# A change to a kernel

A Trainium2 kernel in Tile for eight cores. Each change is traced through the code before it is run; then its result is given, and at the end why.

## The inputs

From the reference program:

~~~python
D_MODEL = 2048
BATCH = 1
SEQ = 256
DEPTH = 2
DEC_BATCH = 1
DEC_SEQ = 512
PAST_LEN = 128
HEAD_DIM = 64
N_HEADS_TOTAL = D_MODEL // HEAD_DIM
H_C = N_HEADS_TOTAL // 4
H_A = (N_HEADS_TOTAL - H_C) // 2
H_B = N_HEADS_TOTAL - H_C - H_A
KV_A = H_A // 4
KV_B = H_B // 4
KV_C = H_C // 4
C_PATTERNS = ((128, 1), (512, 4), (2048, 16))
N_C_GROUPS = len(C_PATTERNS)
D_MIX = (H_A + H_B + H_C) * HEAD_DIM
BLOCK = 128
WIN_A = 128
GRID_W = 64
ROPE_THETA = 10000.0
T5_BUCKETS = 32
T5_MAX_DISTANCE = 1024
N_BIAS_HEADS = H_A + N_C_GROUPS * H_C
RMS_EPS = 1e-6
NEG_INF = -1e30
SPLIT_SIZES = (
    H_A * HEAD_DIM, KV_A * HEAD_DIM, KV_A * HEAD_DIM, H_A * HEAD_DIM,
    H_B * HEAD_DIM, KV_B * HEAD_DIM, KV_B * HEAD_DIM, H_B * HEAD_DIM,
    N_C_GROUPS * H_C * HEAD_DIM, N_C_GROUPS * KV_C * HEAD_DIM, N_C_GROUPS * KV_C * HEAD_DIM, H_C * HEAD_DIM,
)
D_IN_PROJ = sum(SPLIT_SIZES)
kernel_name = "hybrid_parallel_group_encoder"
_drawn_inputs = setup_float32
def setup_float32(seed: int = 0) -> dict:
    key = jax.random.key(0)
    ks = jax.random.split(key, 13)
    f32 = jnp.float32
    return {
        "x_prompt": jax.random.normal(ks[0], (BATCH, SEQ, D_MODEL), f32),
        "x_sample": jax.random.normal(ks[1], (DEC_BATCH, DEC_SEQ, D_MODEL), f32),
        "ln_g": 1.0 + 0.05 * jax.random.normal(ks[2], (DEPTH, D_MODEL), f32),
        "w_in": jax.random.normal(ks[3], (DEPTH, D_MODEL, D_IN_PROJ), f32) * D_MODEL ** -0.5,
        "q_norm_a": 1.0 + 0.05 * jax.random.normal(ks[4], (DEPTH, HEAD_DIM), f32),
        "k_norm_a": 1.0 + 0.05 * jax.random.normal(ks[5], (DEPTH, HEAD_DIM), f32),
        "sink_a": 0.5 * jax.random.normal(ks[6], (DEPTH, H_A), f32),
        "q_norm_b": 1.0 + 0.05 * jax.random.normal(ks[7], (DEPTH, HEAD_DIM), f32),
        "k_norm_b": 1.0 + 0.05 * jax.random.normal(ks[8], (DEPTH, HEAD_DIM), f32),
        "q_norm_c": 1.0 + 0.05 * jax.random.normal(ks[9], (DEPTH, HEAD_DIM), f32),
        "k_norm_c": 1.0 + 0.05 * jax.random.normal(ks[10], (DEPTH, HEAD_DIM), f32),
        "rel_bias": 0.1 * jax.random.normal(ks[11], (T5_BUCKETS, N_BIAS_HEADS), f32),
        "w_out": jax.random.normal(ks[12], (DEPTH, D_MIX, D_MODEL), f32) * D_MIX ** -0.5,
    }
def setup_float32(seed=0):
    import zlib
    import numpy as np
    out = dict(_drawn_inputs(seed))
    spreads = {}
    factors = {'ln_g': 6.004,
     'q_norm_a': 8.0,
     'k_norm_a': 8.0,
     'sink_a': 8.0,
     'q_norm_b': 8.0,
     'k_norm_b': 8.0,
     'q_norm_c': 8.0,
     'k_norm_c': 8.0,
     'rel_bias': 8.0}
    for name, (base, spread) in spreads.items():
        noise = np.random.default_rng([zlib.crc32(name.encode()), seed]).standard_normal(out[name].shape)
        drawn = base * np.exp(spread * noise) if base else spread * noise
        out[name] = jnp.asarray(drawn.astype(out[name].dtype))
    for name, factor in factors.items():
        out[name] = (out[name] * factor).astype(out[name].dtype)
    return out
def setup_inputs():
    return {k: jnp.asarray(v).astype(jnp.bfloat16) for k, v in setup_float32(0).items()}
~~~

## The kernel

This version passes the check below. Parts that the changes do not touch are left out, as marked.

~~~python
import contextlib
import math
import numpy as np
import ml_dtypes
import concourse.bass as bass
from concourse import mybir
dt = mybir.dt
ALU = mybir.AluOpType
ACTF = mybir.ActivationFunctionType
AX = mybir.AxisListType
F32, F32R, F16, BF = dt.float32, dt.float32r, dt.float16, dt.bfloat16
ALL = [list(range(8))]
EPS = 1e-6
NEG = -1e30
TOK = 768
NCH = 16
S_U2 = 1.0 / 64.0
S_MIX = 1.0 / 16.0
WT = 33
NW = 2 * WT + 1
# ... lines 21 to 36 left out
def _consts():
# ... lines 38 to 68 left out
    fl = np.zeros((8, 128, 8), np.float32)
    for pid in range(8):
        a = 1.0 if pid < 4 else 0.0
        j = pid // 2
        fl[pid, :, 0] = a
        fl[pid, :, 1] = 1 - a
        fl[pid, :, 2] = NEG * (1 - a)
# ... lines 76 to 83 stand in the diff
    bo = np.zeros((128, 128), np.float32)
    bo[:64, :64] = 1 / 64
    bo[64:, 64:] = 1 / 64
    c["bones"] = bo
    return c
def kernel(tc, ins, outs):
    nc = tc.nc
    pid = nc.partition_id()
# ... lines 92 to 94 left out
    rem = within(pid - hi * 4, 0, 3)
# ... lines 96 to 99 left out
    cst = {k: nc.inline_tensor(v, name="cst_" + k) for k, v in _consts().items()}
    cst = {k: (v.ap() if hasattr(v, "ap") and callable(v.ap) else v) for k, v in cst.items()}
    SB = tc.tile_pool(name="sb", bufs=1)
    UP = tc.tile_pool(name="up", bufs=1)
    ST = tc.tile_pool(name="st", bufs=1)
    WK = tc.tile_pool(name="wk", bufs=2)
    PB = tc.tile_pool(name="pb", bufs=5, space=bass.MemoryType.PSUM)
    PX = tc.tile_pool(name="px", bufs=3, space=bass.MemoryType.PSUM)
    DR = tc.tile_pool(name="dr", bufs=1, space=bass.MemoryType.DRAM)
    with SB as sb, UP as up, WK as wk, PB as pb, PX as px, DR as dr, contextlib.ExitStack() as es_:
        st = es_.enter_context(ST)
        nc.scalar.preload_act_table_set("natural_log_exp_and_others")
        id32 = sb.tile([128, 128], F32, name="id32", tag="id32")
        nc.sync.dma_start(out=id32[:], in_=cst["ident"][:, :])
        id16 = sb.tile([128, 128], F16, name="id16", tag="id16")
# ... lines 115 to 122 left out
        for c in range(2):
            t = st.tile([128, 6, 1024], BF, name="xn", tag="xn", bufs=2)
            for b in range(2):
                nc.scalar.dma_start(out=t[b * 64:b * 64 + 64, 0:2, :], in_=XR[0][b][:, :, c * 1024:(c + 1) * 1024])
# ... lines 127 to 140 stand in the diff
        nc.sync.dma_start(out=ohg[:], in_=cst["ohg"][:, :])
        jf = sb.tile([128, 128], BF, name="jf", tag="jf")
        nc.sync.dma_start(out=jf[:], in_=cst["flip"][:, :])
# ... lines 144 to 146 left out
        for i, n in enumerate(("k_norm_a", "k_norm_b", "k_norm_c", "q_norm_a", "q_norm_b", "q_norm_c")):
            nc.gpsimd.dma_start(out=nt[2 * i:2 * i + 2, :].rearrange("l (d p) -> l d p", d=2), in_=ins[n][:, :].unsqueeze(1).to_broadcast([2, 2, 64]))
        nc.gpsimd.dma_start(out=nt[12:14, :], in_=ins["ln_g"][1][bass.ds(pid * 256, 256)].rearrange("(t p) -> t p", p=128))
        pg = px.tile([128, 16], BF, name="pg", tag="aux")
# ... lines 151 to 171 stand in the diff
            for k in range(4):
                kt = c * 4 + k
                ps = px.tile([128, TOK], BF, name="pst", tag="aux")
# ... lines 175 to 180 left out
            for b in range(6):
                junk = wk.tile([128, 512], BF, name="junk", tag="rr")
                if b % 3 == 1:
# ... lines 184 to 189 stand in the diff
            koff = 768 + 1920 * jj + 4608 * hi - 1856 * cj
            voff = 960 + 1920 * jj + 4800 * hi - 1856 * cj
            ko = [within(koff + 64 * x + 64 * x * hi, 0, 6592) for x in range(3)]
            vo = [within(voff + 64 * x + 64 * x * hi, 0, 6592) for x in range(3)]
            qo = ab_base + 192 * rem
            qc = [3840 + 512 * g + 64 * pid for g in range(3)]
# ... lines 196 to 213 left out
            wo = sb.tile([128, 8, 2, 256], BF, name=f"wo{l}", tag="wo")
# ... lines 215 to 220 left out
        TABS = []
        def load_tables():
# ... lines 223 to 231 left out
            tp = sb.tile([128, 28, 64], BF, name="tabp", tag="tabp")
            tg = sb.tile([128, 4, 128], BF, name="tg", tag="tg")
            nc.sync.dma_start(out=tg[:], in_=win(7168 + 256, 128, 4, 128))
            tgp = sb.tile([128, 5, 64], BF, name="tgp", tag="tgp")
            for rl in range(2):
                ps_ = slice((1 - rl) * 64, (1 - rl) * 64 + 64)
# ... lines 238 to 243 stand in the diff
        ones32 = sb.tile([128, 128], F32, name="ones32", tag="ones32")
        nc.vector.memset(ones32[:], 1.0)
# ... lines 246 to 248 left out
        nc.vector.tensor_scalar(out=ones_s[:], in0=ones32[:], scalar1=1.0 / (16 * 2048), scalar2=None, op0=ALU.mult)
        pn = px.tile([128, 14], BF, name="pn", tag="aux")
# ... lines 251 to 278 stand in the diff
            t3 = wk.tile([128, 3], F32, name="t3", tag="tiny3")
            for i, n in enumerate(("ka", "kb", "kc")):
                nc.vector.tensor_scalar(out=t3[:, i:i + 1], in0=nv[n], scalar1=flags[:, 3 + i:4 + i], scalar2=None, op0=ALU.mult)
# ... lines 282 to 285 left out
        def rope_tables(l):
            D = F32 if l == 0 else F16
            m = 1 if l == 0 else 2
            out = []
            for nm, N, gains in (("k", 384, kgain[l]), ("q", TOK, qgain[l])):
                for cs, g in (("cos", 0), ("sin", 1)):
                    if nm == "q" and cs == "sin":
                        P = 64
                    else:
                        P = 128
                    b = wk.tile([128, TOK], F32, name="rtb", tag="w768")
                    if nm == "k":
                        nc.scalar.dma_start(out=b[:, :N], in_=cst[cs][bass.ds(kty, 1), :, bass.ds(half * 384, 384)].rearrange("o p t -> (o p) t"))
                    else:
                        nc.scalar.dma_start(out=b[0:64, :], in_=cst[cs][bass.ds(hi, 1), 0:64, :].rearrange("o p t -> (o p) t"))
# ... lines 301 to 307 stand in the diff
            eb = sb.tile([1, TOK], F32R, name="epsb", tag="epsb")
            epb = sb.tile([128, 1], F32, name="epb", tag="epb")
            nc.vector.memset(epb[:], EPS * s * s)
            rb = sb.tile([128, TOK], F32, name="rb", tag="rb")
# ... lines 312 to 319 left out
            dg = wk.tile([128, 6, 128], F32R, name="dg", tag="sqr")
# ... lines 321 to 330 left out
        late = es_.enter_context(tc.tile_pool(name="late", bufs=1, reuse_waits="tile"))
        xres = sb.tile([128, 2, TOK], F32, name="xres", tag="xres")
        def load_res():
# ... lines 334 to 338 left out
            for t in range(2):
                ps = px.tile([128, TOK], BF, name="pst", tag="aux")
# ... lines 341 to 355 stand in the diff
                lw = lambda kt: wt[:, kt, :]
            if dyn:
# ... lines 358 to 396 stand in the diff
            KD = F32 if l == 0 else F16
            QD = F32R if l == 0 else F16
            ckg, skg, cqg, sqg = rts
            kA = sb.tile([128, 384], KD, name=f"kA{l}", tag="kA")
            kB = sb.tile([64, 384], KD, name=f"kB{l}", tag="kB")
# ... lines 402 to 417 stand in the diff
                nc.tensor.transpose(pv[:, b, 0:128], vA[:, b * 128:(b + 1) * 128], id16[:])
                nc.tensor.transpose(pv[:, b, 128:192], vB[64:128, b * 128:(b + 1) * 128], id16[64:128, 64:128])
# ... lines 420 to 422 left out
            with tc.collective(replica_groups=ALL, shared_outs=[kd[:], vall[:]], sems=1) as cc:
                (sm,) = cc.sems
                n = cc.remote_dma_broadcast_einops(kd[:, 0:128, :], kA[:], remote_sem=sm, repeat="R p c -> S R p c")
# ... lines 426 to 444 stand in the diff
                nc.scalar.activation(out=ge[:], in_=gc[:], func=ACTF.Exp, scale=-1.0)
# ... lines 446 to 455 stand in the diff
                t, p0 = kt[i % 3], (i // 3) * 64
                dst = (t[p0:p0 + 64, :].bitcast(F32) if l == 0 else t[p0:p0 + 64, :]).rearrange("p (h t) -> p h t", h=2)
# ... lines 458 to 461 left out
                nc.sync.dma_start(out=dst, in_=kd[bass.ds(sd, 2), bass.ds(x64, 64), :].rearrange("h r t -> r h t"))
                for h_ in range(2):
# ... lines 464 to 581 stand in the diff
        pall = wk.tile([128, TOK], F32, name="pall", tag="w768")
        with tc.collective(replica_groups=ALL, shared_outs=[u2[:], pall[:]], sems=2) as cc:
            ns = []
            for pi, (c0, c1, mx_) in enumerate(((256, TOK, "mixS"), (0, 256, "mixP"))):
                N = c1 - c0
                u2l = late.tile([128, 2, N], F16, name=f"u2l{pi}", tag=mx_)
                sqs = []
                for t in range(2):
                    acc = pb.tile([128, 512], F32, name="acc", tag="sc")
# ... lines 591 to 601 stand in the diff
                nc.vector.tensor_copy(out=part[:, :N], in_=ps[0:16, :N])
                n = cc.remote_dma_broadcast_einops(u2[:, :, :, c0:c1], u2l[:], remote_sem=cc.sems[pi], repeat="R p a t -> S p R a t")
                n += cc.remote_dma_broadcast_einops(pall[:, c0:c1], part[:, :N], remote_sem=cc.sems[pi], repeat="R p c -> S (R p) c")
                ns.append((n, c0, c1))
            for pi, (n, c0, c1) in enumerate(ns):
                cc.wait_inc(cc.sems[pi], n, acquire=[u2[:, :, :, c0:c1], pall[:, c0:c1]])
# ... lines 608 to 616 left out
        wo, mall = layer(1, u2[:].rearrange("p r a t -> p (r a) t"), weights1, stats1, rts1)
# ... lines 618 to 620 left out
        with tc.collective(replica_groups=ALL, shared_outs=[oall[:]], sems=6) as cc:
            ns = []
            for b in (2, 3, 4, 5, 0, 1):
# ... lines 624 to 632 left out
                n = cc.remote_dma_broadcast_einops(oall[:, :, b, :], xf[:, b, :], remote_sem=cc.sems[b], repeat="R p c -> S p R c")
                ns.append((b, n))
            for b, n in ns:
                cc.wait_inc(cc.sems[b], n, acquire=[oall[:, :, b, :]])
# ... lines 637 to 642 left out
~~~

## The check

Each version is built for the chip and then run in the instruction-level simulator with its race detector on. The run must end, and the outputs must be finite and agree with the reference within bounds. A version can fail by a data race, a semaphore race, a deadlock, NaN or inf, wrong values, a read of memory that it has not written, or a refusal by the build. The simulator fills memory that was never written with NaN and refuses most reads of bytes that still belong to an earlier tile. Tile gives a tile its slot at its first write; tiles of one tag take their slots in the order in which the code first writes them, while other ready work may be reordered; a deadlock over slots is found when the kernel is built.

## Change 1, to the kernel above

~~~diff
--- before.py
+++ after.py
@@ -76,8 +76,9 @@
         fl[pid, :, 3] = 1.0 if j == 0 else 0.0
         fl[pid, :, 4] = 1.0 if j == 1 else 0.0
         fl[pid, :, 5] = 1.0 if j >= 2 else 0.0
-        fl[pid, :, 6] = NEG
-        fl[pid, 0:3, 6] = NEG * a
+        fl[pid, :, 6] = -NEG
+        fl[pid, 0:3, 6] = -NEG * a
+        fl[pid, :, 7] = -a
     c["flags"] = fl
     c["ident"] = np.eye(128, dtype=np.float32)
     c["flip"] = np.eye(128, dtype=np.float32)[::-1].astype(ml_dtypes.bfloat16)
@@ -127,14 +128,14 @@
             for d in range(2):
                 nc.sync.dma_start(out=t[:, 2:6, d * 512:(d + 1) * 512], in_=XR[1][:, :, c * 1024 + d * 512:c * 1024 + (d + 1) * 512])
             xn += [t[:, :, 0:512], t[:, :, 512:1024]]
+        flags = sb.tile([128, 8], F32, name="flags", tag="flags")
+        nc.gpsimd.dma_start(out=flags[:], in_=cst["flags"][bass.ds(pid, 1), :, :].rearrange("o p f -> (o p) f"))
         rbs = sb.tile([34, 6], BF, name="rbs", tag="rbs")
         nc.gpsimd.dma_start(out=rbs[32:34, :], in_=cst["neg"][:, :])
         with nc.allow_non_contiguous_dma(reason="small"):
             nc.gpsimd.dma_start(out=rbs[0:32, 0:3], in_=ins["rel_bias"][:, bass.ds(rem * 3, 3)])
             for g in range(3):
                 nc.gpsimd.dma_start(out=rbs[0:32, 3 + g:4 + g], in_=ins["rel_bias"][:, bass.ds(12 + 8 * g + pid, 1)])
-        flags = sb.tile([128, 8], F32, name="flags", tag="flags")
-        nc.sync.dma_start(out=flags[:], in_=cst["flags"][bass.ds(pid, 1), :, :].rearrange("o p f -> (o p) f"))
         oh = sb.tile([34, 7 * NW], BF, name="oh", tag="kA")
         nc.sync.dma_start(out=oh[:], in_=cst["oh"][:, :])
         ohg = sb.tile([34, 385], BF, name="ohg", tag="kB")
@@ -151,21 +152,6 @@
         nc.tensor.transpose(pg[:], glr[:], idb[0:16, 0:16])
         glf = sb.tile([128, NCH], F32, name="glf", tag="glf")
         nc.vector.tensor_copy(out=glf[:], in_=pg[:])
-        rbf = sb.tile([34, 6], BF, name="rbf", tag="rbf")
-        nc.vector.tensor_scalar(out=rbf[:, 0:3], in0=rbs[:, 0:3], scalar1=flags[0:34, 0:1], scalar2=None, op0=ALU.mult)
-        nc.vector.tensor_copy(out=rbf[:, 3:6], in_=rbs[:, 3:6])
-        ln = sb.tile([4, 7, 256], BF, name="ln", tag="tabp")
-        nc.vector.tensor_scalar(out=ln[:], in0=id32[0:4, 0:1].unsqueeze(2).to_broadcast([4, 7, 256]), scalar1=0.0, scalar2=flags[0:4, 6:7], op0=ALU.mult, op1=ALU.add)
-        gln = sb.tile([2, 6, 256], BF, name="gln", tag="rb")
-        nc.vector.memset(gln[:], NEG)
-        pl = px.tile([4, 7 * NW], F32, name="pl", tag="aux")
-        nc.tensor.matmul(pl[:], rbf[:, 0:4], oh[:], start=True, stop=True)
-        nc.vector.tensor_copy(out=ln[:, :, 127 - WT:128 + WT], in_=pl[:].rearrange("p (d t) -> p d t", t=NW))
-        pl2 = px.tile([2, 385], F32, name="pl2", tag="aux")
-        nc.tensor.matmul(pl2[:], rbf[:, 4:6], ohg[:], start=True, stop=True)
-        nc.vector.tensor_copy(out=gln[:, 1, 63:192], in_=pl2[:, 0:129])
-        nc.vector.tensor_copy(out=gln[:, 4, :], in_=pl2[:, 129:385])
-        LD = dr.tile([4 * 1792 + 1536 + 512], BF, name="lines", tag="lines")
         u1 = up.tile([128, NCH, TOK], F32R, name="u1", tag="u1", offset=0)
         ms4 = sb.tile([128, 6, 4], F32, name="ms4", tag="ms4")
         for c in range(4):
@@ -184,6 +170,21 @@
                     nc.vector.tensor_tensor_reduce(out=junk[:], in0=xn[c][:, b, :], in1=xn[c][:, b, :], scale=1.0, scalar=0.0, op0=ALU.mult, op1=ALU.add, accum_out=ms4[:, b, c:c + 1])
                 else:
                     nc.scalar.activation(out=junk[:], in_=xn[c][:, b, :], func=ACTF.Square, accum_out=ms4[:, b, c:c + 1])
+        rbf = sb.tile([34, 6], BF, name="rbf", tag="rbf")
+        nc.vector.tensor_scalar(out=rbf[:, 0:3], in0=rbs[:, 0:3], scalar1=flags[0:34, 7:8], scalar2=None, op0=ALU.mult)
+        nc.vector.tensor_scalar(out=rbf[:, 3:6], in0=rbs[:, 3:6], scalar1=-1.0, scalar2=None, op0=ALU.mult)
+        ln = sb.tile([4, 7, 256], BF, name="ln", tag="tabp")
+        nc.gpsimd.tensor_scalar(out=ln[:], in0=id32[0:4, 0:1].unsqueeze(2).to_broadcast([4, 7, 256]), scalar1=0.0, scalar2=flags[0:4, 6:7], op0=ALU.mult, op1=ALU.add)
+        gln = sb.tile([2, 6, 256], BF, name="gln", tag="rb")
+        nc.gpsimd.memset(gln[:], -NEG)
+        pl = px.tile([4, 7 * NW], F32, name="pl", tag="aux")
+        nc.tensor.matmul(pl[:], rbf[:, 0:4], oh[:], start=True, stop=True)
+        nc.vector.tensor_copy(out=ln[:, :, 127 - WT:128 + WT], in_=pl[:].rearrange("p (d t) -> p d t", t=NW))
+        pl2 = px.tile([2, 385], F32, name="pl2", tag="aux")
+        nc.tensor.matmul(pl2[:], rbf[:, 4:6], ohg[:], start=True, stop=True)
+        nc.vector.tensor_copy(out=gln[:, 1, 63:192], in_=pl2[:, 0:129])
+        nc.vector.tensor_copy(out=gln[:, 4, :], in_=pl2[:, 129:385])
+        LD = dr.tile([4 * 1792 + 1536 + 512], BF, name="lines", tag="lines")
         w_in, w_out = ins["w_in"], ins["w_out"]
         def load_w(l, hook=None):
             W = w_in[l].rearrange("(t p) c -> p t c", p=128)
@@ -238,6 +239,20 @@
                 nc.sync.dma_start(out=tp[ps_, :, :], in_=win((1 - rl) * 256 + 64, 64, 28, 64))
                 nc.sync.dma_start(out=tgp[ps_, :, :], in_=win(7168 + (1 - rl) * 256 + 64, 64, 5, 64))
             TABS.extend([tab, tp, tg, tgp])
+        def unflip():
+            n = 0
+            for t in TABS:
+                v = t[:].rearrange("p a b -> p (a b)")
+                L = v.shape[1]
+                for a in range(0, L, 512):
+                    b = min(L, a + 512)
+                    ps = px.tile([128, 512], F32, name="uf", tag="aux")
+                    nc.tensor.matmul(ps[:, :b - a], jf[:], v[:, a:b], start=True, stop=True)
+                    if n % 2 == 0:
+                        nc.scalar.copy(out=v[:, a:b], in_=ps[:, :b - a])
+                    else:
+                        nc.vector.tensor_copy(out=v[:, a:b], in_=ps[:, :b - a])
+                    n += 1
         weights = load_w(0, load_tables)
         bones = sb.tile([128, 128], F32R, name="bones", tag="bones")
         nc.vector.tensor_copy(out=bones[:], in_=bo32[:])
@@ -251,28 +266,30 @@
         nc.tensor.transpose(pn[:], nt[:], idb[0:14, 0:14])
         nvf = sb.tile([128, 14], F32, name="nvf", tag="nvf")
         nc.vector.tensor_copy(out=nvf[:], in_=pn[:])
-        with nc.allow_non_contiguous_dma(reason="small"):
-            sinks = []
-            for l in range(2):
-                sk = sb.tile([128, 3], BF, name=f"skb{l}", tag=f"skb{l}")
-                nc.gpsimd.dma_start(out=sk[:], in_=ins["sink_a"][l:l + 1, bass.ds(rem * 3, 3)].to_broadcast([128, 3]))
-                s2 = sb.tile([128, 3], F32, name=f"sk{l}", tag=f"sk{l}")
-                nc.vector.tensor_scalar(out=s2[:], in0=sk[:], scalar1=flags[:, 0:1], scalar2=flags[:, 2:3], op0=ALU.mult, op1=ALU.add)
-                s3 = sb.tile([128, 3], F32, name=f"nsk{l}", tag=f"nsk{l}")
-                nc.vector.tensor_scalar(out=s3[:], in0=s2[:], scalar1=-1.0, scalar2=None, op0=ALU.mult)
-                sinks.append((s2, s3))
-        gl2f = sb.tile([128, 2], F32, name="gl2f", tag="gl2f")
-        nc.vector.tensor_scalar(out=gl2f[:], in0=nvf[:, 12:14], scalar1=S_U2, scalar2=None, op0=ALU.mult)
+        def load_sinks():
+            with nc.allow_non_contiguous_dma(reason="small"):
+                for l in range(2):
+                    sk = sb.tile([128, 3], BF, name=f"skb{l}", tag=f"skb{l}")
+                    nc.gpsimd.dma_start(out=sk[:], in_=ins["sink_a"][l:l + 1, bass.ds(rem * 3, 3)].to_broadcast([128, 3]))
+                    s2 = sb.tile([128, 3], F32, name=f"sk{l}", tag=f"sk{l}")
+                    nc.vector.tensor_scalar(out=s2[:], in0=sk[:], scalar1=flags[:, 0:1], scalar2=flags[:, 2:3], op0=ALU.mult, op1=ALU.add)
+                    s3 = sb.tile([128, 3], F32, name=f"nsk{l}", tag=f"nsk{l}")
+                    nc.vector.tensor_scalar(out=s3[:], in0=s2[:], scalar1=-1.0, scalar2=None, op0=ALU.mult)
+                    sinks.append((s2, s3))
+            gl2f = sb.tile([128, 2], F32, name="gl2f", tag="gl2f")
+            nc.vector.tensor_scalar(out=gl2f[:], in0=nvf[:, 12:14], scalar1=S_U2, scalar2=None, op0=ALU.mult)
+            return gl2f
+        sinks = []
         SWAP = [(i + 16) % 32 for i in range(32)]
         qgain, kgain = [], []
         for l in range(2):
             nv = {n: nvf[:, 2 * i + l:2 * i + l + 1] for i, n in enumerate(("ka", "kb", "kc", "qa", "qb", "qc"))}
             ga = sb.tile([128, 2], F32, name=f"qg{l}", tag=f"qg{l}")
             t1 = wk.tile([128, 2], F32, name="t1", tag="tiny")
-            nc.vector.tensor_scalar(out=t1[0:64, 0:1], in0=nv["qa"][0:64], scalar1=flags[0:64, 0:1], scalar2=0.125, op0=ALU.mult, op1=ALU.mult)
-            nc.vector.tensor_scalar(out=t1[0:64, 1:2], in0=nv["qb"][0:64], scalar1=flags[0:64, 1:2], scalar2=0.125, op0=ALU.mult, op1=ALU.mult)
+            nc.vector.tensor_scalar(out=t1[0:64, 0:1], in0=nv["qa"][0:64], scalar1=flags[0:64, 0:1], scalar2=-0.125, op0=ALU.mult, op1=ALU.mult)
+            nc.vector.tensor_scalar(out=t1[0:64, 1:2], in0=nv["qb"][0:64], scalar1=flags[0:64, 1:2], scalar2=-0.125, op0=ALU.mult, op1=ALU.mult)
             nc.vector.tensor_tensor(out=ga[0:64, 0:1], in0=t1[0:64, 0:1], in1=t1[0:64, 1:2], op=ALU.add)
-            nc.vector.tensor_scalar(out=ga[64:128, 0:1], in0=nv["qc"][64:128], scalar1=0.125, scalar2=None, op0=ALU.mult)
+            nc.vector.tensor_scalar(out=ga[64:128, 0:1], in0=nv["qc"][64:128], scalar1=-0.125, scalar2=None, op0=ALU.mult)
             nc.vector.stream_shuffle(out=ga[:, 1:2], in_=ga[:, 0:1], mask=SWAP)
             qgain.append(ga)
             ka = sb.tile([128, 2], F32, name=f"kg{l}", tag=f"kg{l}")
@@ -301,7 +318,7 @@
                         if cs == "cos":
                             nc.scalar.dma_start(out=b[64:128, :], in_=cst[cs][0, 64:128, :])
                     t = sb.tile([128, m * N], D, name=f"rt{nm}{cs}{l}", tag=f"rt{nm}{cs}")
-                    nc.gpsimd.tensor_scalar(out=t[:P, 0:N], in0=b[:P, :N], scalar1=gains[:P, g:g + 1], scalar2=None, op0=ALU.mult)
+                    nc.scalar.activation(out=t[:P, 0:N], in_=b[:P, :N], func=ACTF.Copy, scale=gains[:P, g:g + 1])
                     out.append(t)
             return out
         def stats(pss, s):
@@ -341,15 +358,12 @@
                 for b in range(6):
                     nc.tensor.transpose(ps[:, b * 128:(b + 1) * 128], xo[:, b, t * 128:(t + 1) * 128], idb[:])
                 nc.vector.tensor_copy(out=xres[:, t, :], in_=ps[:])
-        cast_rr = [0]
         def proj(l, wt, u, dyn):
             if l == 0:
                 wr = []
                 for q in range(4):
                     t = wk.tile([128, 4, 128], F32R, name="wr", tag="wr", bufs=5)
-                    eng = (nc.gpsimd, nc.vector)[cast_rr[0] % 2]
-                    cast_rr[0] += 1
-                    eng.tensor_copy(out=t[:], in_=wt[:, q * 4:q * 4 + 4, :])
+                    nc.gpsimd.tensor_copy(out=t[:], in_=wt[:, q * 4:q * 4 + 4, :])
                     wr.append(t)
                 lw = lambda kt: wr[kt // 4][:, kt % 4, :]
             else:
@@ -358,39 +372,55 @@
                 acc = pb.tile([128, 512], F32, name="acc", tag="sc")
                 for kt in range(NCH):
                     nc.tensor.matmul(acc[:, 0:384], lw(kt), u[:, kt, bass.ds(half * 384, 384)], start=kt == 0, stop=kt == NCH - 1)
-                return [(acc[:, 0:384], 0, 384)]
-            out = []
+                yield (acc[:, 0:384], 0, 384)
+                return
             for a, b in ((256, TOK), (0, 256)):
                 acc = pb.tile([128, 512], F32, name="acc", tag="sc")
-                out.append((acc[:, :b - a], a, b))
-            for kt in range(NCH):
-                for acc, a, b in out:
-                    nc.tensor.matmul(acc, lw(kt), u[:, kt, a:b], start=kt == 0, stop=kt == NCH - 1)
-            return out
-        def normed(l, acc, N, ebrow, cosg, sing, dst, P):
+                for kt in range(NCH):
+                    nc.tensor.matmul(acc[:, :b - a], lw(kt), u[:, kt, a:b], start=kt == 0, stop=kt == NCH - 1)
+                    if kt in ((5, 10) if a else (7,)):
+                        yield None
+                yield (acc[:, :b - a], a, b)
+        def drain(g):
+            for _ in g:
+                pass
+        def normed_g(l, pieces, N, ebrow, cosg, sing, dst, P, extra=None):
             RD = F32 if l == 0 else F16
             sq = wk.tile([128, TOK], F32R, name="sq", tag="sqr")
             raw = wk.tile([128, TOK], RD, name="raw", tag="w768")
-            for ps, a, b in acc:
-                nc.scalar.activation(out=sq[:, a:b], in_=ps, func=ACTF.Square)
-                nc.scalar.copy(out=raw[:, a:b], in_=ps)
             r = wk.tile([128, TOK], F32, name="r", tag="rr")
-            for _, a, b in acc:
+            def ssq(a, b):
                 ps = px.tile([128, 512], F32, name="pss", tag="aux")
                 nc.tensor.matmul(ps[:, :b - a], bones[:], sq[:, a:b], start=True, stop=False)
                 nc.tensor.matmul(ps[:, :b - a], onesr[0:1, :], ebrow(a, b), start=False, stop=True)
                 nc.scalar.activation(out=r[:, a:b], in_=ps[:, :b - a], func=ACTF.Ln)
+            pend = None
+            for piece in pieces:
+                if pend is not None:
+                    ssq(*pend)
+                    pend = None
+                if piece is not None:
+                    ps, a, b = piece
+                    nc.scalar.activation(out=sq[:, a:b], in_=ps, func=ACTF.Square)
+                    nc.scalar.copy(out=raw[:, a:b], in_=ps)
+                    pend = (a, b)
+                yield
+            if extra is not None:
+                extra(raw)
+            ssq(*pend)
             r2 = r if l == 0 else wk.tile([128, TOK], F16, name="r2", tag="rr")
-            nc.scalar.activation(out=r2[:, :N], in_=r[:, :N], func=ACTF.Exp, scale=-0.5)
             t1 = wk.tile([128, TOK], RD, name="t1q", tag="w768")
             (nc.gpsimd if l == 0 else nc.vector).tensor_tensor(out=t1[:, :N], in0=raw[:, :N], in1=cosg[:, :N], op=ALU.mult)
             sh = wk.tile([128, TOK], RD, name="sh", tag="sqr")
             nc.vector.stream_shuffle(out=sh[:P, :N], in_=raw[:P, :N], mask=SWAP)
             nc.vector.tensor_tensor(out=sh[:P, :N], in0=sh[:P, :N], in1=sing[:P, :N], op=ALU.mult)
             nc.vector.tensor_tensor(out=t1[:P, :N], in0=t1[:P, :N], in1=sh[:P, :N], op=ALU.add)
+            nc.scalar.activation(out=r2[:, :N], in_=r[:, :N], func=ACTF.Exp, scale=-0.5)
             D = dst.shape[0]
             nc.vector.tensor_tensor(out=dst, in0=t1[:D, :N], in1=r2[:D, :N], op=ALU.mult)
-            return raw
+            yield
+        gl2f_ = []
+        TPC = []
         def layer(l, u, weights, get_stats, rts):
             wts, wo = weights
             hsl = bass.ds(half * 384, 384)
@@ -402,16 +432,15 @@
             vA = sb.tile([128, 384], F16, name=f"vA{l}", tag="vA")
             vB = sb.tile([128, 384], F16, name=f"vB{l}", tag="vB")
             ebk = lambda a, b: eb[0:1, hsl]
-            acc = proj(l, wts[0], u, True)
+            acc0 = next(proj(l, wts[0], u, True))
             eb, rb = get_stats()
             rbk = wk.tile([128, 384], F32, name="rbk", tag="rbk", bufs=1)
             nc.gpsimd.tensor_copy(out=rbk[:], in_=rb[:, hsl])
-            normed(l, acc, 384, ebk, ckg, skg, kA[:], 128)
-            acc = proj(l, wts[1], u, True)
-            raw = normed(l, acc, 384, ebk, ckg, skg, kB[:], 64)
-            nc.vector.tensor_tensor(out=vB[64:128, :], in0=raw[64:128, 0:384], in1=rbk[64:128, :], op=ALU.mult)
-            acc = proj(l, wts[2], u, True)
-            nc.vector.tensor_tensor(out=vA[:], in0=acc[0][0], in1=rbk[:], op=ALU.mult)
+            drain(normed_g(l, iter([acc0]), 384, ebk, ckg, skg, kA[:], 128))
+            drain(normed_g(l, proj(l, wts[1], u, True), 384, ebk, ckg, skg, kB[:], 64,
+                           extra=lambda raw: nc.vector.tensor_tensor(out=vB[64:128, :], in0=raw[64:128, 0:384], in1=rbk[64:128, :], op=ALU.mult)))
+            acc = next(proj(l, wts[2], u, True))
+            nc.vector.tensor_tensor(out=vA[:], in0=acc[0], in1=rbk[:], op=ALU.mult)
             vs = sb.tile([128, 3, 192], F16, name=f"vs{l}", tag="vs")
             pv = px.tile([128, 3, 192], F16, name="pv", tag="aux")
             for b in range(3):
@@ -426,19 +455,18 @@
                 n += cc.remote_dma_broadcast_einops(kd[:, 128:192, :], kB[:], remote_sem=sm, repeat="R p c -> S R p c")
                 n += cc.remote_dma_broadcast_einops(vall[:], vs[:].rearrange("p a b -> p (a b)"), remote_sem=sm, repeat="R p c -> S p R c")
                 cc.wait_inc(sm, n, acquire=[kd[:], vall[:]])
-            qt, sg = [], []
             ebq = lambda a, b: eb[0:1, a:b]
+            qt = [late.tile([128, TOK], QD, name=f"qt{i}_{l}", tag=f"qt{i}") for i in range(3)]
+            sg = [late.tile([128, TOK], F16, name=f"sg{i}_{l}", tag=f"sg{i}") for i in range(2)]
             def do_q(i):
-                t = late.tile([128, TOK], QD, name=f"qt{i}_{l}", tag=f"qt{i}")
-                acc = proj(l, wts[3 + i], u, False)
-                normed(l, acc, TOK, ebq, cqg, sqg, t[:], 64)
-                qt.append(t)
+                return normed_g(l, proj(l, wts[3 + i], u, False), TOK, ebq, cqg, sqg, qt[i][:], 64)
             def do_g(i):
-                acc = proj(l, wts[6 + i], u, False)
-                t = late.tile([128, TOK], F16, name=f"sg{i}_{l}", tag=f"sg{i}")
                 gr = wk.tile([128, TOK], F16, name="gr", tag="w768")
-                for ps, a, b in acc:
-                    nc.vector.tensor_tensor(out=gr[:, a:b], in0=ps, in1=rb[:, a:b], op=ALU.mult)
+                for piece in proj(l, wts[6 + i], u, False):
+                    if piece is not None:
+                        ps, a, b = piece
+                        nc.vector.tensor_tensor(out=gr[:, a:b], in0=ps, in1=rb[:, a:b], op=ALU.mult)
+                    yield
                 gc = wk.tile([128, TOK], F16, name="gc", tag="w768")
                 nc.vector.tensor_scalar(out=gc[:], in0=gr[:], scalar1=-40.0, scalar2=None, op0=ALU.max)
                 ge = wk.tile([128, TOK], F32, name="ge", tag="rr")
@@ -446,10 +474,10 @@
                 nc.scalar.activation(out=ge[:], in_=ge[:], func=ACTF.Ln, bias=1.0)
                 gs = wk.tile([128, TOK], F16, name="gs", tag="rr")
                 nc.scalar.activation(out=gs[:], in_=ge[:], func=ACTF.Exp, scale=-1.0)
-                nc.vector.tensor_tensor(out=t[:], in0=gr[:], in1=gs[:], op=ALU.mult)
-                sg.append(t)
-            do_q(0)
-            do_g(0)
+                nc.vector.tensor_tensor(out=sg[i][:], in0=gr[:], in1=gs[:], op=ALU.mult)
+                yield
+            drain(do_q(0))
+            drain(do_g(0))
             kt = [late.tile([128, TOK], QD, name=f"kt{i}_{l}", tag=f"kt{i}") for i in range(3)]
             V = late.tile([128, 6, 6, 64], F16, name=f"V{l}", tag="V")
             for i in (0, 3, 1, 4, 2, 5):
@@ -464,118 +492,161 @@
                     vsrc = vall[:, bass.ds(sd + h_, 1), :].rearrange("p o (b c) -> p (o b) c", c=192)
                     nc.gpsimd.tensor_copy(out=V[:, h_ * 3:h_ * 3 + 3, i, :], in_=vsrc[:, :, bass.ds(x64, 64)])
             if l == 0:
+                gl2f_.append(load_sinks())
+                unflip()
                 load_res()
+            drain(do_q(1))
             ev = [0]
             tab, tabp, tg, tgp = TABS
-            def unit(nq, pw, strips, nkb, vmap, ph, mt, qc0, snk, mix):
-                Q = nq * 128
-                p = wk.tile([128, 1024], F16, name="p", tag="p", bufs=3)
-                ng = sum(len(st_[1]) for st_ in strips)
-                one = ng == nq
-                mx = wk.tile([128, 2], F32, name="mx", tag="mx", bufs=6)
-                nm = mx if (one and snk is None) else wk.tile([128, 2], F32, name="nm", tag="nm", bufs=6)
-                den = wk.tile([128, 2], F32, name="den", tag="den", bufs=6)
-                exps = []
-                gi = 0
-                for mms, groups in strips:
-                    s = pb.tile([128, 512], F32, name="s", tag="sc")
-                    for c0, n, qb, i, ks, bias in mms:
-                        p0 = (i // 3) * 64
-                        o = s[:, c0:c0 + n]
-                        nc.tensor.matmul(o, qt[i % 3][p0:p0 + 64, qb * 128:qb * 128 + 128], kt[i % 3][p0:p0 + 64, ks:ks + n], start=True, stop=False)
-                        nc.tensor.matmul(o, jf[:], bias, start=False, stop=True)
-                    gn = len(groups)
-                    w = groups[0][2]
-                    c0 = groups[0][1]
-                    if gn == 2:
-                        nc.vector.reduce_max(out=mx[:, gi:gi + 2], in_=s[:, 0:2 * w].rearrange("p (g w) -> p g w", w=w), axis=AX.X, negate=True)
-                    else:
-                        nc.vector.reduce_max(out=mx[:, gi:gi + 1], in_=s[:, c0:c0 + w], axis=AX.X, negate=True)
-                    if one and snk is not None:
-                        nc.vector.tensor_scalar(out=nm[:, gi:gi + gn], in0=mx[:, gi:gi + gn], scalar1=snk[1], scalar2=None, op0=ALU.min)
-                    for jq, c0, w, pc in groups:
-                        exps.append((s, jq, c0, w, pc, gi))
-                        gi += 1
-                if not one:
-                    nc.vector.tensor_tensor(out=nm[:, 0:1], in0=mx[:, 0:1], in1=mx[:, 1:2], op=ALU.min)
-                es = None
-                if snk is not None:
-                    es = wk.tile([128, 2], F32, name="es", tag="es", bufs=6)
-                for s, jq, c0, w, pc, g in exps:
-                    if snk is not None and g == 0 and len(strips) == 1:
-                        nc.scalar.activation(out=es[:, 0:nq], in_=nm[:, 0:nq], func=ACTF.Exp, bias=snk[0])
-                    nc.scalar.activation(out=p[:, pc:pc + w], in_=s[:, c0:c0 + w], func=ACTF.Exp, bias=nm[:, jq:jq + 1], accum_out=den[:, g:g + 1])
-                    if snk is not None and g == 0 and len(strips) == 2:
-                        nc.scalar.activation(out=es[:, 0:nq], in_=nm[:, 0:nq], func=ACTF.Exp, bias=snk[0])
-                if snk is not None:
-                    nc.vector.tensor_tensor(out=den[:, :nq], in0=den[:, :nq], in1=es[:, :nq], op=ALU.add)
-                elif not one:
-                    nc.vector.tensor_tensor(out=den[:, 0:1], in0=den[:, 0:1], in1=den[:, 1:2], op=ALU.add)
-                ri = wk.tile([128, 2], F32, name="ri", tag="ri", bufs=6)
-                nc.vector.reciprocal(out=ri[:, :nq], in_=den[:, :nq])
-                dg = wk.tile([128, 2, 128], F16, name="dgh", tag="dgh", bufs=3)
-                for jq in range(nq):
-                    nc.vector.tensor_scalar(out=dg[:, jq, :], in0=id16[:], scalar1=ri[:, jq:jq + 1], scalar2=None, op0=ALU.mult)
-                pt = wk.tile([128, 6, 256], F16, name="pt", tag="pt", bufs=2)
-                per = 512 // Q
-                for k0 in range(0, nkb, per):
-                    kn = min(per, nkb - k0)
-                    pp = px.tile([128, 512], F32, name="pp", tag="aux")
-                    for k in range(kn):
-                        for jq in range(nq):
-                            nc.tensor.matmul(pp[:, k * Q + jq * 128:k * Q + jq * 128 + 128], p[:, jq * pw + (k0 + k) * 128:jq * pw + (k0 + k) * 128 + 128], dg[:, jq, :], start=True, stop=True)
-                    dst = pt[:, k0:k0 + kn, 0:Q]
-                    src = pp[:, 0:kn * Q].rearrange("p (k q) -> p k q", q=Q)
-                    ev[0] += 1
-                    if ev[0] % 4 == 0:
-                        nc.vector.tensor_copy(out=dst, in_=src)
-                    else:
-                        nc.scalar.copy(out=dst, in_=src)
-                y = px.tile([128, 256], F32, name="y", tag="aux")
-                nmm = len(vmap)
-                for m, (k, blk, slot, q0, q1) in enumerate(vmap):
-                    nc.tensor.matmul(y[ph:ph + 64, q0:q1], V[:, blk, slot, :], pt[:, k, q0:q1], start=m == 0, stop=m == nmm - 1)
-                mc = qc0 - 256 if qc0 >= 256 else qc0
-                nc.vector.scalar_tensor_tensor(out=mix[ph:ph + 64, mt, mc:mc + Q], in0=y[ph:ph + 64, 0:Q], scalar=S_MIX, in1=sg[mt][ph:ph + 64, qc0:qc0 + Q], op0=ALU.mult, op1=ALU.mult)
+            class Unit:
+                def __init__(self, nq, pw, strips, nkb, vmap, ph, mt, qc0, snk, mix, post=None):
+                    self.a = (nq, pw, strips, nkb, vmap, ph, mt, qc0, snk, mix)
+                    self.post = post
+                def A(self):
+                    nq, pw, strips, nkb, vmap, ph, mt, qc0, snk, mix = self.a
+                    self.p = wk.tile([128, 1024], F16, name="p", tag="p", bufs=4)
+                    self.den = wk.tile([128, 2], F32, name="den", tag="den", bufs=8)
+                    self.nm = wk.tile([128, 2], F32, name="nm", tag="nm", bufs=8)
+                    self.same = sum(len(x[2]) for x in strips) != nq
+                    if self.same:
+                        m0 = wk.tile([128, 2], F32, name="m0", tag="m0", bufs=8)
+                    exps = []
+                    gi = 0
+                    for si, (mms, bias, groups) in enumerate(strips):
+                        s = pb.tile([128, 512], F32, name="s", tag="sc")
+                        for c0, n, qb, i, ks in mms:
+                            p0 = (i // 3) * 64
+                            nc.tensor.matmul(s[:, c0:c0 + n], qt[i % 3][p0:p0 + 64, qb * 128:qb * 128 + 128], kt[i % 3][p0:p0 + 64, ks:ks + n], start=True, stop=True)
+                        for (jq, c0, w, pc), bs in zip(groups, bias):
+                            sv = s[:, c0:c0 + w]
+                            if len(bs.shape) == 3:
+                                sv = sv.rearrange("p (a b) -> p a b", a=bs.shape[1])
+                            if self.same:
+                                acc = m0[:, 0:1] if si == 0 else self.nm[:, 0:1]
+                                init = -NEG if si == 0 else m0[:, 0:1]
+                            else:
+                                acc = self.nm[:, gi:gi + 1]
+                                init = -NEG if snk is None else snk[1]
+                            nc.vector.tensor_tensor_reduce(out=sv, in0=bs, in1=sv, scale=1.0, scalar=init, op0=ALU.add, op1=ALU.min, accum_out=acc)
+                            exps.append((s, jq, c0, w, pc, gi))
+                            gi += 1
+                    for s, jq, c0, w, pc, g in exps:
+                        nc.scalar.activation(out=self.p[:, pc:pc + w], in_=s[:, c0:c0 + w], func=ACTF.Exp, bias=self.nm[:, jq:jq + 1], scale=-1.0, accum_out=self.den[:, g:g + 1])
+                    if snk is not None:
+                        self.es = wk.tile([128, 2], F32, name="es", tag="es", bufs=8)
+                        nc.scalar.activation(out=self.es[:, 0:nq], in_=self.nm[:, 0:nq], func=ACTF.Exp, bias=snk[0])
+                def C(self):
+                    nq, pw, strips, nkb, vmap, ph, mt, qc0, snk, mix = self.a
+                    den = self.den
+                    if snk is not None:
+                        nc.vector.tensor_tensor(out=den[:, :nq], in0=den[:, :nq], in1=self.es[:, :nq], op=ALU.add)
+                    elif self.same:
+                        nc.vector.tensor_tensor(out=den[:, 0:1], in0=den[:, 0:1], in1=den[:, 1:2], op=ALU.add)
+                    ri = wk.tile([128, 2], F32, name="ri", tag="ri", bufs=8)
+                    nc.vector.reciprocal(out=ri[:, :nq], in_=den[:, :nq])
+                    self.dg = wk.tile([128, 2, 128], F16, name="dgh", tag="dgh", bufs=3)
+                    for jq in range(nq):
+                        nc.vector.tensor_scalar(out=self.dg[:, jq, :], in0=id16[:], scalar1=ri[:, jq:jq + 1], scalar2=None, op0=ALU.mult)
+                def D(self):
+                    nq, pw, strips, nkb, vmap, ph, mt, qc0, snk, mix = self.a
+                    Q = nq * 128
+                    p, dg = self.p, self.dg
+                    self.pt = wk.tile([128, 6, 256], F16, name="pt", tag="pt", bufs=2)
+                    per = 512 // Q
+                    for k0 in range(0, nkb, per):
+                        kn = min(per, nkb - k0)
+                        pp = px.tile([128, 512], F32, name="pp", tag="aux")
+                        for k in range(kn):
+                            for jq in range(nq):
+                                nc.tensor.matmul(pp[:, k * Q + jq * 128:k * Q + jq * 128 + 128], p[:, jq * pw + (k0 + k) * 128:jq * pw + (k0 + k) * 128 + 128], dg[:, jq, :], start=True, stop=True)
+                        dst = self.pt[:, k0:k0 + kn, 0:Q]
+                        src = pp[:, 0:kn * Q].rearrange("p (k q) -> p k q", q=Q)
+                        ev[0] += 1
+                        if ev[0] % 2 == 0:
+                            nc.vector.tensor_copy(out=dst, in_=src)
+                        else:
+                            nc.scalar.copy(out=dst, in_=src)
+                def E(self):
+                    nq, pw, strips, nkb, vmap, ph, mt, qc0, snk, mix = self.a
+                    Q = nq * 128
+                    y = px.tile([128, 256], F32, name="y", tag="aux")
+                    nmm = len(vmap)
+                    for m, (k, blk, slot, q0, q1) in enumerate(vmap):
+                        nc.tensor.matmul(y[ph:ph + 64, q0:q1], V[:, blk, slot, :], self.pt[:, k, q0:q1], start=m == 0, stop=m == nmm - 1)
+                    mc = qc0 - 256 if qc0 >= 256 else qc0
+                    nc.vector.scalar_tensor_tensor(out=mix[ph:ph + 64, mt, mc:mc + Q], in0=y[ph:ph + 64, 0:Q], scalar=S_MIX, in1=sg[mt][ph:ph + 64, qc0:qc0 + Q], op0=ALU.mult, op1=ALU.mult)
+                    if self.post is not None:
+                        self.post()
+            def run_units(units, t0, t1, filler):
+                n = len(units)
+                with tc.manual_schedule(engines={mybir.EngineType.PE}):
+                    for t in range(t0, t1):
+                        if 0 <= t - 3 < n:
+                            units[t - 3].E()
+                        if 0 <= t - 2 < n:
+                            units[t - 2].D()
+                        if 0 <= t - 1 < n:
+                            units[t - 1].C()
+                        if t < n:
+                            units[t].A()
+                        if filler is not None:
+                            next(filler, None)
             fl = lambda ap: ap.rearrange("p a b -> p (a b)")
             TB = lambda i, r: fl(tab[:, 7 * i + 3 - r:7 * i + 7 - r, :])
             TP = lambda i, b: fl(tabp[:, 7 * i + 2 - 2 * b:7 * i + 6 - 2 * b, :])
             SK = lambda i: (sinks[l][0][:, i:i + 1], sinks[l][1][:, i:i + 1])
             def ab_s(i):
-                for pr in range(2):
-                    unit(2, 512, [([(0, 512, 2 + r, i, 256, TB(i, r))], [(r - 2 * pr, 0, 512, (r - 2 * pr) * 512)]) for r in (2 * pr, 2 * pr + 1)], 4,
-                         [(k, 2 + k, i, 0, 256) for k in range(4)], (i % 2) * 64, i // 2, 256 + pr * 256, SK(i), mixS)
+                return [
+                    Unit(2, 512, [([(0, 512, 2 + r, i, 256)], [TB(i, r)], [(r - 2 * pr, 0, 512, (r - 2 * pr) * 512)]) for r in (2 * pr, 2 * pr + 1)], 4,
+                         [(k, 2 + k, i, 0, 256) for k in range(4)], (i % 2) * 64, i // 2, 256 + pr * 256, SK(i), mixS) for pr in range(2)]
             def ab_p(i):
-                unit(2, 256, [([(b * 256, 256, b, i, 0, TP(i, b)) for b in range(2)], [(b, b * 256, 256, b * 256) for b in range(2)])], 2,
+                return Unit(2, 256, [([(b * 256, 256, b, i, 0) for b in range(2)], [TP(i, b) for b in range(2)], [(b, b * 256, 256, b * 256) for b in range(2)])], 2,
                      [(k, k, i, 0, 256) for k in range(2)], (i % 2) * 64, i // 2, 0, SK(i), mixP)
-            def c_s(r):
-                unit(1, 768, [([(0, 512, 2 + r, 3, 256, TB(3, r))], [(0, 0, 512, 0)]),
-                              ([(g * 128, 128, 2 + r, 4 + g, 256 + r * 128, tg[:, 3 * g, :]) for g in range(2)], [(0, 0, 256, 512)])], 6,
-                     [(k, 2 + k, 3, 0, 128) for k in range(4)] + [(4 + g, 2 + r, 4 + g, 0, 128) for g in range(2)], 64, 1, 256 + r * 128, None, mixS)
-            def c_p():
-                unit(2, 512, [([(0, 256, b, 3, 0, TP(3, b))] + [(256 + g * 128, 128, b, 4 + g, b * 128, fl(tgp[:, 3 * g:3 * g + 2, :])) for g in range(2)], [(b, 0, 512, b * 512)]) for b in range(2)], 4,
-                     [(0, 0, 3, 0, 256), (1, 1, 3, 0, 256)] + [(2 + g, b, 4 + g, b * 128, b * 128 + 128) for g in range(2) for b in range(2)], 64, 1, 0, None, mixP)
+            def c_s(r, post=None):
+                return Unit(1, 768, [([(0, 512, 2 + r, 3, 256)], [TB(3, r)], [(0, 0, 512, 0)]),
+                                     ([(g * 128, 128, 2 + r, 4 + g, 256 + r * 128) for g in range(2)], [tg[:, 0:4:3, :]], [(0, 0, 256, 512)])], 6,
+                     [(k, 2 + k, 3, 0, 128) for k in range(4)] + [(4 + g, 2 + r, 4 + g, 0, 128) for g in range(2)], 64, 1, 256 + r * 128, None, mixS, post)
+            def c_p(post=None):
+                return Unit(2, 512, [([(0, 256, b, 3, 0)] + [(256 + g * 128, 128, b, 4 + g, b * 128) for g in range(2)], [TPC[b][:]], [(b, 0, 512, b * 512)]) for b in range(2)], 4,
+                            [(0, 0, 3, 0, 256), (1, 1, 3, 0, 256)] + [(2 + g, b, 4 + g, b * 128, b * 128 + 128) for g in range(2) for b in range(2)], 64, 1, 0, None, mixP, post)
             mixS = late.tile([128, 2, 512], F16, name=f"mixS{l}", tag="mixS")
             mixP = late.tile([128, 2, 256], F16, name=f"mixP{l}", tag="mixP")
-            do_q(1)
-            ab_s(0)
-            do_q(2)
-            ab_s(1)
-            do_g(1)
-            ab_s(2)
+            if l == 0:
+                for b in range(2):
+                    t = sb.tile([128, 512], BF, name=f"tpc{b}", tag=f"tpc{b}")
+                    nc.gpsimd.tensor_copy(out=t[:, 0:256], in_=TP(3, b))
+                    for g in range(2):
+                        nc.gpsimd.tensor_copy(out=t[:, 256 + g * 128:384 + g * 128], in_=fl(tgp[:, 3 * g:3 * g + 2, :]))
+                    TPC.append(t)
             mall = up.tile([128, 8, 2, TOK], F16, name=f"mall{l}", tag=f"mall{l}", offset=0)
-            with tc.collective(replica_groups=ALL, shared_outs=[mall[:]], sems=2) as cc:
-                for r in range(4):
-                    c_s(r)
-                n0 = cc.remote_dma_broadcast_einops(mall[:, :, :, 256:TOK], mixS[:], remote_sem=cc.sems[0], repeat="R p a t -> S p R a t")
-                for i in range(3):
-                    ab_p(i)
-                c_p()
-                n1 = cc.remote_dma_broadcast_einops(mall[:, :, :, 0:256], mixP[:], remote_sem=cc.sems[1], repeat="R p a t -> S p R a t")
-                cc.wait_inc(cc.sems[0], n0, acquire=[mall[:, :, :, 256:TOK]])
-                cc.wait_inc(cc.sems[1], n1, acquire=[mall[:, :, :, 0:256]])
+            box = []
+            cnt = []
+            def send(k):
+                def f():
+                    cc = box[0]
+                    out, src = ((mall[:, :, 0, 256:TOK], mixS[:, 0, :]), (mall[:, :, 1, 256:TOK], mixS[:, 1, :]), (mall[:, :, :, 0:256], mixP[:]))[k]
+                    pat = "R p t -> S p R t" if k < 2 else "R p a t -> S p R a t"
+                    cnt.append(cc.remote_dma_broadcast_einops(out, src, remote_sem=cc.sems[k], repeat=pat))
+                return f
+            units = ab_s(0) + ab_s(1) + ab_s(2) + [c_s(r, send(1) if r == 3 else None) for r in range(4)] + [ab_p(i) for i in range(3)] + [c_p(send(2))]
+            units[3].post = None
+            def fill():
+                yield from do_q(2)
+                yield from do_g(1)
+            f = fill()
+            run_units(units, 0, 5, f)
+            with tc.manual_schedule(engines={mybir.EngineType.PE}):
+                drain(f)
+            with tc.collective(replica_groups=ALL, shared_outs=[mall[:]], sems=3) as cc:
+                box.append(cc)
+                units[5].post = send(0)
+                run_units(units, 5, len(units) + 3, None)
+                cc.wait_inc(cc.sems[0], cnt[0], acquire=[mall[:, :, 0, 256:TOK]])
+                cc.wait_inc(cc.sems[1], cnt[1], acquire=[mall[:, :, 1, 256:TOK]])
+                cc.wait_inc(cc.sems[2], cnt[2], acquire=[mall[:, :, :, 0:256]])
             return wo, mall
-        wo, mall = layer(0, u1, weights, stats0, rope_tables(0))
+        rts0 = rope_tables(0)
+        wo, mall = layer(0, u1, weights, stats0, rts0)
         rts1 = rope_tables(1)
         weights1 = load_w(1)
         u2 = up.tile([128, 8, 2, TOK], F16, name="u2", tag="u2", offset=24576)
@@ -591,11 +662,11 @@
                     for k in range(16):
                         nc.tensor.matmul(acc[:, :N], wo[:, k // 2, k % 2, t * 128:(t + 1) * 128], mall[:, k // 2, k % 2, c0:c1], start=k == 0, stop=k == 15)
                     nc.vector.scalar_tensor_tensor(out=xres[:, t, c0:c1], in0=acc[:, :N], scalar=1.0 / S_MIX, in1=xres[:, t, c0:c1], op0=ALU.mult, op1=ALU.add)
-                    nc.scalar.activation(out=u2l[:, t, :], in_=xres[:, t, c0:c1], func=ACTF.Copy, scale=gl2f[:, t:t + 1])
+                    nc.scalar.activation(out=u2l[:, t, :], in_=xres[:, t, c0:c1], func=ACTF.Copy, scale=gl2f_[0][:, t:t + 1])
                     sq = wk.tile([128, TOK], F32R, name="sq", tag="sqr")
                     nc.gpsimd.tensor_tensor(out=sq[:, :N], in0=xres[:, t, c0:c1], in1=xres[:, t, c0:c1], op=ALU.mult)
                     sqs.append(sq)
-                part = wk.tile([16, 512], F32, name="part", tag="part", bufs=1)
+                part = wk.tile([16, 512], F32, name="part", tag="rr")
                 ps = px.tile([128, 512], F32, name="pss", tag="aux")
                 for t in range(2):
                     nc.tensor.matmul(ps[:, :N], onesr[:], sqs[t][:, :N], start=t == 0, stop=t == 1)
~~~

### Trace

1. Hunks in diff order.
 - Flags: column 6 sign changed, column 7 added as `-a`.
 - `flags` DMA moved to the gpsimd queue, ahead of `rbs`.
 - Bias-line block (`rbf`, `ln`, `gln`, `pl`, `pl2`, `LD`) moved after the square loop; signs negated; two fills moved to GpSimd.
 - `unflip()` added: in-place flip of `TABS` through `aux` banks.
 - Sinks and `gl2f` wrapped in `load_sinks()`; q gains negated.
 - Rope multiply moved from GpSimd to ScalarE.
 - `proj` and `normed` become generators; `wr` casts all on GpSimd.
 - `layer`: `qt`/`sg` tiles named up front, `do_q`/`do_g` are generators, `unit` becomes class `Unit` with phases A, C, D, E; `run_units` has a fixed PE order with a filler; `TPC` added; `mall` sent in three parts with `sems=3`.
 - Tail: `gl2f_[0]`, and `part` now in tag `rr`.

2. Sign algebra. `qgain` is scaled by -0.125 for rows 0:64 and 64:128, and `ga[:, 1:2]` is shuffled from it, so sin follows. Scores in PSUM are therefore -q·k. `rbf` is multiplied by `-a` or -1.0, and `ln`, `gln` are filled with +1e30 where -1e30 stood. A then takes a min and `Exp` with `scale=-1.0, bias=nm`, giving exp(score - max). The initial value `snk[1]` is -sink, and `es` is exp(nm + sink). For a = 0, `s2` is -1e30 and `es` is 0. The signs are consistent.

3. Moved flags and bias block. Column 7 exists, because `fl` is `(8, 128, 8)`. `flags[0:34, 7:8]` covers the same 34 partitions as `rbs[:, 0:3]`, filled by `rbs[32:34, :]` and `rbs[0:32, ...]`. `ln` and `gln` are SBUF tiles, so the GpSimd fills touch no PSUM. The PSUM copies from `pl` and `pl2` stay on VectorE. How `LD` is filled is left out; the line `LD = dr.tile(...)` stands before `load_tables` in both versions.

4. `unflip`. The widths of `tp`, `tg`, `tgp` are 28·64 = 1792, 4·128 = 512, 5·64 = 320, in chunks of at most 512 fp32, one bank each. Each chunk is read by the matmul and written from `ps` afterwards, so reading precedes overwriting by data dependence. Is 0·1e30 a NaN? It is 0, so the permutation leaves values intact. It runs in layer 0 only, before `TPC` copies from `tabp` and `tgp`.

5. `load_sinks` is called before the first `SK`, and `gl2f_[0]` is read only after layer 0. Its loop variable `l` is local. The rope `activation` reads SBUF with a [P,1] scale, which the Trainium skill lists as an ACTIVATE operand.

6. `tensor_tensor_reduce` in A has `in0=bs` from SBUF and `in1=sv` from PSUM, output to the fp32 PSUM strip. The Trainium skill's PSUM page allows VectorE one tensor input from PSUM, and this has exactly one. Shapes: `TB` 512, `TP` 256, `TPC[b]` 512 and `tg[:, 0:4:3, :]` as [2,128] against `sv` split with a = 2. Groups: `c_s` has 2 against nq = 1, so `same` holds and `m0` feeds `nm`. `ab_s`, `ab_p` and `c_p` have 2 against nq = 2. All close.

7. Generators at the K projections. `next(proj(l, wts[0], u, True))` runs all 16 matmuls to the yield. `acc` from `wts[2]` is a tuple, and `acc[0]` is the PSUM view. In `normed_g`, with one piece, `pend` is (0,384) and `ssq(*pend)` runs after the loop. `ebk` is called only after `eb` is bound.

8. Slots of the units. `p` has 4 buffers: A(t) needs the slot of unit t-4, whose D came at step t-2. `pt` has 2: D of unit u needs E of u-2, issued one step earlier. `dgh` has 3, released by D. `aux` and `sc` strips are freed by VectorE and ScalarE reads, save where an operand is missing. No slot cycle appears here.

9. Who writes `qt[2]` before the first read? The only writer is `do_q(2)`, in the filler:
 `yield from do_q(2)` / `yield from do_g(1)`.
`qt[0]` and `qt[1]` come from `drain(do_q(0))` and `drain(do_q(1))`. Declaring `qt = [late.tile(...) ...]` writes nothing.

10. Unit numbering: `ab_s(0)` gives units 0, 1; `ab_s(1)` gives 2, 3; `ab_s(2)` gives 4, 5. Unit 4 has i = 2, so A reads `qt[i % 3][p0:p0 + 64, ...]` = `qt[2][0:64, 256:384]` for r = 0, and 384:512 for r = 1.

11. Yields of `do_q(2)`. `proj` with a = 256 yields None after kt 5 and 10, then the piece (256,768); with a = 0, None after kt 7, then the piece (0,256). `normed_g` yields once for each of those five. The write `nc.vector.tensor_tensor(out=dst, ...)` stands after the loop, so it needs a sixth `next`.

12. `run_units(units, 0, 5, f)` steps, with the filler last in each step:
 - t=0: A(0), next 1 (kt 0–5).
 - t=1: C(0), A(1), next 2 (kt to 10).
 - t=2: D(0), C(1), A(2), next 3 (piece 256–768).
 - t=3: E(0), D(1), C(2), A(3), next 4 (kt 0–7 of the second piece, then `ssq(256, 768)`).
 - t=4: E(1), D(2), C(3), A(4), next 5 (piece 0–256).
After t=4 the sixth `next` comes from `drain(f)`. So A(4) is traced before the write of `qt2`, by two calls of the filler: the fifth and the sixth.

13. Can a dependency repair that? The write is recorded after the read, so it orders behind the read; no wait of A(4) can name it. The PE order is also fixed by `manual_schedule`. The first touch of `qt2_0` is thus a matmul read of a tile that has never been written and has no slot. In layer 1 `qt2_1` would repeat it.

14. Would the read be harmless if only part were needed? Columns 256:512 are exactly the prompt-excluded queries of unit 4 and feed `mixS`; they are real operands of `s`. The suspicion stands.

15. Remaining places. E(0) at t=3 uses `sg[0]`, drained earlier. E(4) at t=7 uses `sg[1]`, written by `drain(f)`. `send(0)` fires in E(5), after units 0–3 wrote `mixS[:, 0, :]`. `send(1)` follows the last `c_s`, and `send(2)` the last `c_p`. `cnt` is appended in order 0, 1, 2, matching the three waits. `part` in `rr` as [16,512] is written in full over `:N` before its send.

16. Weighing: the one fault found is the read of `qt2` by A(4) before any write, certain on every schedule because it is fixed in program order. The forecast is a read of unwritten memory. A complaint while building about the tile without a slot, or NaN from the unwritten bytes, are the lesser alternatives.

Verdict before the run: it reads memory that it has not written, or goes out of bounds (chance of passing: 4 in 100).

### Result

The version read memory that it had not written, or went out of bounds.

~~~text
concourse.bass_interp.WorkerFailure: Worker process crashed during simulation: 1 (exit code 1), 2 (exit code 1), 4 (exit code 1), 5 (exit code 1), 7 (exit code 1), 8 (exit code 1)
Worker 1 raised RuntimeError: Attempt to read data for sbuf tensor qt2_0_622 (id: 120) accessed memory that's potentially conflicting with
- xn_135 (line 125, id: 11)
(The other workers' errors are in this exception's `raised`, and on stderr.)
~~~

## Trying a fix

Steps 9 to 13 found it: the message's `qt2_0_622` is the `qt[2]` that A(4) reads before the sixth `next` writes it, and `xn_135` is the earlier tile whose bytes it covers. Ending the first run at step 4 lets `drain(f)` write `qt[2]` first, in both layers.

~~~diff
--- before.py
+++ after.py
@@ -635,5 +635,5 @@
                 yield from do_g(1)
             f = fill()
-            run_units(units, 0, 5, f)
+            run_units(units, 0, 4, f)
             with tc.manual_schedule(engines={mybir.EngineType.PE}):
                 drain(f)
@@ -641,5 +641,5 @@
                 box.append(cc)
                 units[5].post = send(0)
-                run_units(units, 5, len(units) + 3, None)
+                run_units(units, 4, len(units) + 3, None)
                 cc.wait_inc(cc.sems[0], cnt[0], acquire=[mall[:, :, 0, 256:TOK]])
                 cc.wait_inc(cc.sems[1], cnt[1], acquire=[mall[:, :, 1, 256:TOK]])
~~~

Steps 0 to 3 read only `qt[0]` and `qt[1]`. `drain(f)` then finishes `do_q(2)` and `do_g(1)` before A(4) and before E(4), which needs `sg[1]`. No step is lost, and E(5) still carries `send(0)`. No tile is added, and step 4 merely moves into the collective. The risk is a second fault behind the first one, in the new sends or the values of the later units, which the stopped run never judged. Chance of passing: 77 in 100.

The patched version passed the check.

The run confirms that with step 4 after `drain(f)` the sends, slots and values pass in both layers; the patched version was not run on a chip. The patch cures the fault. It gives up the PE interleaving of step 4 alone, and steps 0 to 3 keep theirs: the last part of `do_q(2)` and all of `do_g(1)` now precede A(4), though A(4) needs only `qt[2]`. Draining `do_q(2)` alone before step 4 is another place, untested.

## Why change 1 failed

Tile tracks dependencies from the accesses in the order in which the code issues them, so a reader must come after its writer in the code's own order. A filler that is advanced one `next` per step gives no such order by itself. Before the change `do_q(2)` ran whole between `ab_s(0)` and `ab_s(1)`, so its last write stood ahead of `ab_s(2)`.

The Trainium skill says matmuls start and complete in program order, and kt 8 to 15 of the second piece stand behind A(4). A chip would thus also read stale bytes and compute wrong scores (not run).

The trace in hindsight. The forecast was right. Steps 11 and 12 decided it: the write needs six calls, and four come before A(4). The five yields, units 4 and 5, columns 256:512 and the slot distances in step 8 hold when recounted. The failing run settles what step 16 left open: the fault showed in the simulator as refused bytes of an earlier tile, not as NaN, and the build had accepted the early read. The failing run stopped before the repeat in layer 1 that step 13 adds. The patched version passed, so no second fault lay behind the first. Step 3 rests on left-out lines for how `LD` is filled; the pass of the patched version raises nothing against it.

To carry over. When a producer is turned into a generator that fills gaps between consumer steps, count the `next` calls up to its final write and compare that with the calls issued before the first consumer of its result.
